# Splitting the further pass's gate/up copy, transpose, SwiGLU and down projection into two pipelined halves

A Trainium2 kernel in raw Bass, reviewed for correctness before it was run.

## The reference

~~~python
import math
import jax, jax.numpy as jnp
from jax import lax
import numpy as np
D_MODEL = 1024
BATCH = 1
SEQ = 256
DEPTH = 1
CHUNK = 64
Q_BLOCK = 128
DA_HEADS = 8
DA_HEAD_DIM = 64
SB_HEADS = 16
SB_HEAD_DIM = 64
DA_QK = DA_HEADS * DA_HEAD_DIM
DA_V = DA_HEADS * 2 * DA_HEAD_DIM
SB_W = SB_HEADS * SB_HEAD_DIM
IN_SIZES = (DA_QK, DA_QK, DA_QK, DA_QK, DA_V, SB_W, SB_W, SB_W, D_MODEL, D_MODEL)
IN_COLS = sum(IN_SIZES)
N_EXPERTS = 32
TOP_K = 4
D_EXPERT = D_MODEL
SWIGLU_LIMIT = 7.0
SWIGLU_ALPHA = 1.702
EXPERT_BLOCK = 256
EPS = 1e-6
kernel_name = "hybrid_diffattn_stickbreak_moe_adaln"
def rms_norm(x, g):
    x32 = x.astype(jnp.float32)
    y = x32 * lax.rsqrt(jnp.mean(x32 * x32, axis=-1, keepdims=True) + EPS)
    return (y * g.astype(jnp.float32)).astype(x.dtype)
def alibi_slopes(n_heads):
    return jnp.asarray([2.0 ** (-8.0 * (i + 1) / n_heads) for i in range(n_heads)], jnp.float32)
def to_qblocks(a):
    b, s, h, d = a.shape
    return a.reshape(b, s // Q_BLOCK, Q_BLOCK, h, d).transpose(1, 0, 3, 2, 4)
def from_qblocks(a):
    nb, b, h, qb, d = a.shape
    return a.transpose(1, 0, 3, 2, 4).reshape(b, nb * qb, h, d)
def differential_attention(q1, q2, k1, k2, v, lam):
    s_len = q1.shape[1]
    scale = 1.0 / math.sqrt(DA_HEAD_DIM)
    k1t = k1.astype(jnp.float32).transpose(0, 2, 1, 3)
    k2t = k2.astype(jnp.float32).transpose(0, 2, 1, 3)
    vt = v.astype(jnp.float32).transpose(0, 2, 1, 3)
    slopes = alibi_slopes(DA_HEADS)
    kpos = jnp.arange(s_len)
    def step(args):
        qa, qb, bi = args
        qpos = bi * Q_BLOCK + jnp.arange(Q_BLOCK)
        allowed = (kpos[None, :] // CHUNK) <= (qpos[:, None] // CHUNK)
        dist = jnp.abs(qpos[:, None] - kpos[None, :]).astype(jnp.float32)
        bias = -slopes[:, None, None] * dist[None]
        s1 = jnp.einsum('bhqd,bhkd->bhqk', qa, k1t) * scale + bias
        s2 = jnp.einsum('bhqd,bhkd->bhqk', qb, k2t) * scale + bias
        s1 = jnp.where(allowed, s1, -jnp.inf)
        s2 = jnp.where(allowed, s2, -jnp.inf)
        w = jax.nn.softmax(s1, axis=-1) - lam * jax.nn.softmax(s2, axis=-1)
        return jnp.einsum('bhqk,bhkd->bhqd', w, vt)
    nb = s_len // Q_BLOCK
    out = lax.map(step, (to_qblocks(q1.astype(jnp.float32)), to_qblocks(q2.astype(jnp.float32)),
                         jnp.arange(nb)))
    return from_qblocks(out)
def stick_breaking_attention(q, k, v):
    s_len = q.shape[1]
    scale = 1.0 / math.sqrt(SB_HEAD_DIM)
    kt = k.astype(jnp.float32).transpose(0, 2, 1, 3)
    vt = v.astype(jnp.float32).transpose(0, 2, 1, 3)
    kpos = jnp.arange(s_len)
    def step(args):
        qb, bi = args
        qpos = bi * Q_BLOCK + jnp.arange(Q_BLOCK)
        strict = kpos[None, :] < qpos[:, None]
        z = jnp.einsum('bhqd,bhkd->bhqk', qb, kt) * scale
        log1m = jnp.where(strict, -jax.nn.softplus(z), 0.0)
        suffix = lax.cumsum(log1m, axis=3, reverse=True) - log1m
        a = jnp.where(strict, jnp.exp(jax.nn.log_sigmoid(z) + suffix), 0.0)
        return jnp.einsum('bhqk,bhkd->bhqd', a, vt)
    nb = s_len // Q_BLOCK
    out = lax.map(step, (to_qblocks(q.astype(jnp.float32)), jnp.arange(nb)))
    return from_qblocks(out)
def token_mixer(h, layer, w_in, lam_q1, lam_k1, lam_q2, lam_k2, subln_g, w_pa, w_pb, w_o):
    b, s, _ = h.shape
    proj = h @ w_in
    offs = np.cumsum(IN_SIZES)[:-1].tolist()
    q1, q2, k1, k2, va, qs, ks, vs, ga, gb = jnp.split(proj, offs, axis=-1)
    hd = (b, s, DA_HEADS, DA_HEAD_DIM)
    lam_init = 0.8 - 0.6 * math.exp(-0.3 * layer)
    lam = (jnp.exp(jnp.sum(lam_q1.astype(jnp.float32) * lam_k1.astype(jnp.float32)))
           - jnp.exp(jnp.sum(lam_q2.astype(jnp.float32) * lam_k2.astype(jnp.float32))) + lam_init)
    oa = differential_attention(q1.reshape(hd), q2.reshape(hd), k1.reshape(hd), k2.reshape(hd),
                                va.reshape(b, s, DA_HEADS, 2 * DA_HEAD_DIM), lam)
    oa = rms_norm(oa, subln_g) * (1.0 - lam_init)
    oa = oa.reshape(b, s, DA_V).astype(h.dtype)
    sd = (b, s, SB_HEADS, SB_HEAD_DIM)
    ob = stick_breaking_attention(qs.reshape(sd), ks.reshape(sd), vs.reshape(sd))
    ob = ob.reshape(b, s, SB_W).astype(h.dtype)
    merged = jax.nn.sigmoid(ga) * (oa @ w_pa) + jax.nn.sigmoid(gb) * (ob @ w_pb)
    return merged @ w_o
def moe_ffn(h, router_w, router_b, w_gu, b_gu, w_down, b_down):
    b, s, d = h.shape
    n = b * s
    t = h.reshape(n, d)
    logits = (t @ router_w + router_b).astype(jnp.float32)
    top_val, top_idx = lax.top_k(logits, TOP_K)
    gates = jax.nn.softmax(top_val, axis=-1)
    m = n * TOP_K
    e = top_idx.reshape(m)
    tok = jnp.arange(m) // TOP_K
    wts = gates.reshape(m)
    order = jnp.argsort(e, stable=True)
    e_s = e[order]
    counts = jnp.bincount(e, length=N_EXPERTS)
    padded = ((counts + EXPERT_BLOCK - 1) // EXPERT_BLOCK) * EXPERT_BLOCK
    pad_end = jnp.cumsum(padded)
    pad_start = pad_end - padded
    grp_start = jnp.cumsum(counts) - counts
    dest = pad_start[e_s] + (jnp.arange(m) - grp_start[e_s])
    n_blocks = -(-m // EXPERT_BLOCK) + N_EXPERTS
    n_slots = n_blocks * EXPERT_BLOCK
    slot_tok = jnp.full((n_slots,), n, jnp.int32).at[dest].set(tok[order].astype(jnp.int32))
    slot_w = jnp.zeros((n_slots,), jnp.float32).at[dest].set(wts[order])
    blk_exp = jnp.minimum(jnp.searchsorted(pad_end, jnp.arange(n_blocks) * EXPERT_BLOCK, side='right'),
                          N_EXPERTS - 1)
    t_pad = jnp.concatenate([t, jnp.zeros((1, d), t.dtype)], axis=0)
    xb = t_pad[slot_tok].reshape(n_blocks, EXPERT_BLOCK, d)
    def expert_block(args):
        xe, eid = args
        gu = xe @ w_gu[eid] + b_gu[eid]
        g, u = jnp.split(gu, 2, axis=-1)
        g = jnp.minimum(g, SWIGLU_LIMIT)
        u = jnp.clip(u, -SWIGLU_LIMIT, SWIGLU_LIMIT)
        act = (u + 1.0) * (g * jax.nn.sigmoid(SWIGLU_ALPHA * g))
        return act @ w_down[eid] + b_down[eid]
    yb = lax.map(expert_block, (xb, blk_exp))
    y = (yb.reshape(n_slots, d).astype(jnp.float32) * slot_w[:, None]).astype(t.dtype)
    out = jax.ops.segment_sum(y, slot_tok, num_segments=n + 1)[:n]
    return out.reshape(b, s, d)
def setup_inputs(seed: int = 0) -> dict:
    key = jax.random.key(seed)
    ks = jax.random.split(key, 24)
    f32 = jnp.float32
    D, E, F = D_MODEL, N_EXPERTS, D_EXPERT
    nrm = lambda k, shape, s: jax.random.normal(k, shape, f32) * s
    return {
        "x": nrm(ks[0], (BATCH, SEQ, D), 1.0),
        "c": nrm(ks[1], (BATCH, D), 1.0),
        "w_ada": nrm(ks[2], (DEPTH, D, 6 * D), 0.5 * D ** -0.5),
        "b_ada": nrm(ks[3], (DEPTH, 6 * D), 0.02),
        "norm1_g": 1.0 + nrm(ks[4], (DEPTH, D), 0.02),
        "w_in": nrm(ks[5], (DEPTH, D, IN_COLS), D ** -0.5),
        "lam_q1": nrm(ks[6], (DEPTH, DA_HEAD_DIM), 0.1),
        "lam_k1": nrm(ks[7], (DEPTH, DA_HEAD_DIM), 0.1),
        "lam_q2": nrm(ks[8], (DEPTH, DA_HEAD_DIM), 0.1),
        "lam_k2": nrm(ks[9], (DEPTH, DA_HEAD_DIM), 0.1),
        "subln_g": 1.0 + nrm(ks[10], (DEPTH, 2 * DA_HEAD_DIM), 0.02),
        "w_pa": nrm(ks[11], (DEPTH, DA_V, D), DA_V ** -0.5),
        "w_pb": nrm(ks[12], (DEPTH, SB_W, D), SB_W ** -0.5),
        "w_o": nrm(ks[13], (DEPTH, D, D), D ** -0.5),
        "norm2_g": 1.0 + nrm(ks[14], (DEPTH, D), 0.02),
        "router_w": nrm(ks[15], (DEPTH, D, E), D ** -0.5),
        "router_b": nrm(ks[16], (DEPTH, E), 0.01),
        "w_gu": nrm(ks[17], (DEPTH, E, D, 2 * F), D ** -0.5),
        "b_gu": nrm(ks[18], (DEPTH, E, 2 * F), 0.02),
        "w_down": nrm(ks[19], (DEPTH, E, F, D), F ** -0.5),
        "b_down": nrm(ks[20], (DEPTH, E, D), 0.02),
        "final_g": 1.0 + nrm(ks[21], (D,), 0.02),
    }
def reference(x, c, w_ada, b_ada, norm1_g, w_in, lam_q1, lam_k1, lam_q2, lam_k2, subln_g,
              w_pa, w_pb, w_o, norm2_g, router_w, router_b, w_gu, b_gu, w_down, b_down, final_g):
    for l in range(DEPTH):
        mod = (c @ w_ada[l] + b_ada[l])[:, None, :]
        sh1, sc1, g1, sh2, sc2, g2 = jnp.split(mod, 6, axis=-1)
        h = rms_norm(x, norm1_g[l]) * (1.0 + sc1) + sh1
        x = x + g1 * token_mixer(h, l, w_in[l], lam_q1[l], lam_k1[l], lam_q2[l], lam_k2[l],
                                 subln_g[l], w_pa[l], w_pb[l], w_o[l])
        h = rms_norm(x, norm2_g[l]) * (1.0 + sc2) + sh2
        x = x + g2 * moe_ffn(h, router_w[l], router_b[l], w_gu[l], b_gu[l], w_down[l], b_down[l])
    return rms_norm(x, final_g)
_drawn_inputs = setup_inputs
def setup_inputs(seed=0):
    import zlib
    import numpy as np
    out = dict(_drawn_inputs(seed))
    spreads = {}
    factors = {'norm1_g': 3.512,
     'lam_q1': 4.032,
     'lam_k2': 8.0,
     'subln_g': 10.862,
     'b_gu': 8.0,
     'b_down': 34.804,
     'final_g': 20.578,
     'norm2_g': 3.26,
     'router_b': 4.493}
    for name, (base, spread) in spreads.items():
        noise = np.random.default_rng([zlib.crc32(name.encode()), seed]).standard_normal(out[name].shape)
        drawn = base * np.exp(spread * noise) if base else spread * noise
        out[name] = __import__('jax').numpy.asarray(drawn.astype(out[name].dtype))
    for name, factor in factors.items():
        out[name] = (out[name] * factor).astype(out[name].dtype)
    return out
~~~

## The kernel before

This version passed the check below.

Parts that the change does not touch are left out, as marked.

~~~python
import math
from contextlib import ExitStack
import concourse.bass as bass
import numpy as np
from concourse import mybir
F32 = mybir.dt.float32
I32 = mybir.dt.int32
ALU = mybir.AluOpType
ACT = mybir.ActivationFunctionType
AX = mybir.AxisListType
P = 128
D = 1024
T = 256
KT = D // P
TT = T // P
DH = 64
DAH, SBH = 8, 16
CHUNKMASK = 64
NE, TOPK = 32, 4
EPS = 1e-6
LAM_INIT = 0.8 - 0.6 * math.exp(-0.3 * 0)
FAR = 1e30
LIMIT, ALPHA = 7.0, 1.702
CW = 512
ADA = 12
ADA_COLS = 2048
ADA_PARTS = 3
GROUPS = ([("in", g) for g in range(3)]
# ... lines 29 to 32 left out
POS = {group: n for n, group in enumerate(GROUPS)}
FILL = {group: n for n, group in enumerate(group for group in GROUPS if group[0] != "ada")}
VALUES = (4, 5, 10, 11)
CAP = 64
FCAP = 32
FURTHER_BLOCKS = (T - CAP) // FCAP
PAIRS = NE // 2
TOGETHER = NE // 2
# ... lines 41 to 51 left out
def build(nc, x, c, w_ada, b_ada, norm1_g, w_in, lam_q1, lam_k1, lam_q2, lam_k2, subln_g, w_pa, w_pb, w_o,
          norm2_g, router_w, router_b, w_gu, b_gu, w_down, b_down, final_g, out):
    ctx = ExitStack()
    with ctx:
        def sb(name, shape, dt=F32):
            return ctx.enter_context(nc.sbuf_tensor(name, shape, dt))
        def sem(name):
            return ctx.enter_context(nc.semaphore(name))
# ... lines 60 to 149 left out
        bank = [ctx.enter_context(nc.psum_tensor(f"bank{n}", [P, 512], F32)) for n in range(8)]
# ... lines 151 to 283 left out
        USES = [7] * 4 + [8] * 4 + [0] * 8
        def ada_chunk(kt, a):
            chunk = down_ring[:, kt, :] if kt < 4 else gu_ring[:, 7 + kt, :]
            return chunk.rearrange("p (q n) -> p q n", q=2)[:, :, a * CW:(a + 1) * CW]
        def further_count(eng, expert):
            return eng.value_load(passes[0:1, 0, bass.ds(expert, 1)], min_val=0, max_val=FURTHER_BLOCKS)
        def further_passes(eng, expert, count, one_pass):
            with eng.If(count > 0):
                before_it = eng.value_load(passes[0:1, 1, bass.ds(expert, 1)], min_val=0, max_val=T * TOPK // FCAP)
# ... lines 293 to 298 left out
        MATRICES = ((POS["in", 12], POS["in", 13]), (POS["in", 14], POS["in", 15]),
                    (POS["pa", 0], POS["pa", 1]), (POS["pb", 0], POS["pb", 1]))
        LAST_FILL = (FILL["in", 13], FILL["in", 15], FILL["pa", 1], FILL["pb", 1])
        TURN_OAT, TURN_G1B, TURN_MERGED, TURN_G2B = 24, 28, 30, 34
        EMPTIED_HT = KT
        block = ctx.enter_context(nc.Block())
        @block.sync
        def _(sp):
            def load_gu(expert, half, j):
                first = 8 * half + 2 * j
                sp.dma_start(gu_ring[:, first:first + 2, :].rearrange("p r n -> p (r n)"),
                             w_gu[0, bass.ds(expert, 1), j * 2 * P:(j + 1) * 2 * P, :]
                             .rearrange("a (p r) n -> p (a r n)", r=2)).then_inc(slot_in[first], 16)
            def load_down(expert, a):
                sp.dma_start(down_ring[:, 2 * a:2 * a + 2, :].rearrange("p s n -> p (s n)"),
                             w_down[0, bass.ds(expert, 1), a * 4 * P:(a + 1) * 4 * P, :]
                             .rearrange("a (p r) n -> p (a r n)", r=4)).then_inc(down_in[a], 16)
            def load_group_chunk(n, h):
                w, g = GROUPS[n]
# ... lines 318 to 436 left out
        def _(pool):
# ... lines 438 to 442 left out
            own.then(nc.gpsimd.memset(ident[:], 0.0))
            tri(ident[:], 1.0, ALU.not_equal, 0, -1, 1).then_inc(consts, 1)
            nc.gpsimd.iota(dist[:, 0:128], pattern=[[-1, 128]], base=0, channel_multiplier=1,
                           allow_small_or_imprecise_dtypes=True).then_inc(consts, 1)
# ... lines 447 to 465 left out
        def _(act):
            own = Order(act, act_own)
            A = nc.scalar.activation
# ... lines 469 to 485 left out
            def copy_rows(part_):
                act.wait_ge(ada_summed, part_)
                A(rows[part_], bank[5][:, :], ACT.Copy).then_inc(rows_ready, 1)
            act.wait_ge(ada_first, 1)
            A(rows[0][:, 0:T], bank[5][:, 0:T], ACT.Copy).then_inc(rows_ready, 1)
            for kt in range(KT):
                if kt % 4 == 0:
# ... lines 493 to 495 left out
                A(hT[:, kt, :], bank[kt // 2][:, (kt % 2) * T:(kt % 2 + 1) * T], ACT.Identity,
                  scale=a1[:, kt:kt + 1], bias=mod[:, M_SH1 + kt:M_SH1 + kt + 1]).then_inc(emptied, 1)
            def value_copy(branch, n):
                act.wait_ge(product_done, 6 * branch + (1, 3, 5, 5)[n])
# ... lines 500 to 502 left out
            def empty(g, h, turn):
# ... lines 504 to 510 left out
                dst = qkT[:, branch, 4 * n + 2 * h:4 * n + 2 * h + 2, :].rearrange("p b t -> p (b t)")
                A(dst, src, ACT.Copy, scale=DH ** -0.5 if n < 2 else 1.0).then_inc(emptied, 1)
            def differential(s):
                if s < DAH:
# ... lines 515 to 522 left out
                if s >= 3:
                    h = s - 3
                    act.wait_ge(wT_done, h + 1)
                    if h >= 2:
                        act.wait_ge(pv_done, h - 1)
                    A(da_wT[:, h % 2, :], bank[6][:, 0:384], ACT.Copy).then_inc(wT_ready, 1)
            for g in range(12):
                for h in range(2):
# ... lines 531 to 538 left out
            A(osq[:], osq[:], ACT.Sqrt).then_inc(root_ready, 1)
            nc.scalar.preload_act_table(ACT.Sigmoid)
            def keep_and_stop(h):
                act.wait_ge(z_done, h + 1)
                if h >= 2:
                    act.wait_ge(sba_ready, h - 1)
                z = bank[2 + h % 4][:, 0:384]
                A(sb_q[:, h % 2, :], z, ACT.Sigmoid, scale=-1.0).then_inc(beta_ready, 1)
                if h >= 3:
                    act.wait_ge(sbaT_done, h - 2)
                A(sb_s[:, h % 3, :], z, ACT.Sigmoid).then_inc(sigma_ready, 1)
            def turned(h):
                act.wait_ge(sbaT_done, h + 1)
                if h >= 3:
                    act.wait_ge(sbpv_done, h - 2)
                A(sb_a[:, h % 3, :], bank[2 + h % 4][:, 0:384], ACT.Copy).then_inc(sbaT_ready, 1)
            def matrix_copy(m, n):
                act.wait_ge(product_done, 12 + 6 * m + (1, 3, 4, 4)[n])
                tt, half = ((0, 0), (1, 1), (0, 1), (1, 0))[n]
                A(gate_and_branch[m][:, tt, half * CW:(half + 1) * CW], bank[((0, 1, 0, 0), (2, 3, 2, 2))[m == 3][n]][:, :],
                  ACT.Copy).then_inc(m_copied, 1)
            def gate_sigmoid(m, tt):
                act.wait_ge(parts_added, 10 + 5 * m + 5)
                A(gate_and_branch[m][:, tt, :], gate_and_branch[m][:, tt, :], ACT.Sigmoid).then_inc(sigmoid_ready, 1)
            def oaT_copy(n):
                act.wait_ge(rowsT_done, n + 1)
                A(oaT[:, 2 * n:2 * n + 2, :].rearrange("p k t -> p (k t)"), bank[1][:, :], ACT.Copy,
                  scale=nsub[:, 0:1]).then_inc(emptied, 1)
            for s in range(28):
                for n in {12: (0,), 13: (1, 2), 14: (3,)}.get(s, ()):
# ... lines 569 to 573 left out
                if s == 20:
                    for n in range(2):
                        act.wait_ge(gains_done, n + 1)
                        A(g1b[:, n * 512:(n + 1) * 512], bank[6 + n][:, :], ACT.Copy).then_inc(emptied, 1)
                if s % 2 == 0 and 2 <= s < SBH + 2:
                    turned(s - 2)
# ... lines 580 to 583 left out
            for tt in range(TT):
                for a in range(2):
                    act.wait_ge(rowsT_done, 5 + tt)
                    A(mergedT[:, 4 * a:4 * a + 4, tt * P:(tt + 1) * P],
                      bank[(6, 4)[tt] + a][:, :].rearrange("p (k t) -> p k t", k=4), ACT.Copy).then_inc(emptied, 1)
            for tt in range(TT):
                act.wait_ge(xT_done, 5 + 2 * tt)
                A(x1T[:, 0:4, tt * P:(tt + 1) * P], bank[(2, 0)[tt]][:, :].rearrange("p (k t) -> p k t", k=4), ACT.Copy
                  ).then_inc(x1T_low, 1)
                act.wait_ge(x1_ready, 2 * tt + 2)
# ... lines 594 to 596 left out
            for tt in range(TT):
                act.wait_ge(top_ready, tt + 1)
                A(r_b[:, tt, :], lg[:, tt, :], ACT.Exp, bias=small[:, tt:tt + 1]).then_inc(gexp_ready, 1)
            act.wait_ge(gains_done, 3)
            A(g2b, bank[6][:, :], ACT.Copy).then_inc(emptied, 1)
            def copy_back(item):
                act.wait_ge(back_done, item + 2)
                A(back[:], bank[5][:, 0:T], ACT.Copy).then_inc(back_ready, 1)
            def by_pairs(columns):
                return columns.rearrange("s (b p r) -> s b r p", p=P, r=2)
            def by_fours(columns):
                return columns.rearrange("s (p j) -> s j p", j=4)
            def in_blocks(columns):
                return columns.rearrange("s (j p) -> s j p", p=P)
            def copy_taken(item):
                act.wait_ge(taken_done, item + 1)
                A(x_raw.rearrange("s (b r p) -> s b r p", b=2, r=2), by_pairs(bank[4][:, :]), ACT.Copy).then_inc(xraw_ready, 1)
            def expert(item):
                count = further_count(act, item)
                act.wait_ge(g_done, item + 1)
                A(in_blocks(g_raw), by_fours(bank[0][:, :]), ACT.Copy).then_inc(raw_ready, 1)
                act.wait_ge(gmin_ready, item + 1)
                A(sig, g_sb, ACT.Sigmoid, scale=ALPHA).then_inc(sig_ready, 1)
                act.wait_ge(gu_used, item * 8 + 8)
                A(in_blocks(u_raw), by_fours(bank[1][:, :]), ACT.Copy).then_inc(raw_ready, 1)
                copy_taken(item + 1)
                copy_back(item)
                further_passes(act, item, count, further)
                act.wait_ge(first_half_in, 16)
            def further(b, k):
                act.wait_ge(f_taken, k + 1)
                A(in_blocks(f_x), bank[1][:, 0:2 * P].rearrange("s (p r) -> s r p", r=2), ACT.Copy).then_inc(f_xraw, 1)
                act.wait_ge(f_back_done, k + 1)
                A(f_back, bank[5][:, 0:T], ACT.Copy).then_inc(f_back_ready, 1)
                act.wait_ge(f_gu_done, k + 2)
                A(in_blocks(g_raw), by_fours(bank[0][:, :]), ACT.Copy).then_inc(f_raw, 1)
                act.wait_ge(f_gmin, k + 1)
                A(sig[:, :, :, 0:FCAP], g_sb[:, :, :, 0:FCAP], ACT.Sigmoid, scale=ALPHA).then_inc(f_sig, 1)
            copy_taken(0)
            copy_back(-1)
            act.wait_ge(passes_ready, 1)
            nc.scalar.preload_act_table(ACT.Sigmoid)
            with act.Fori(0, NE) as n:
                expert(n)
            A(small[:, 0:1], stat[:, 4:5], ACT.Sqrt)
            def final_root(tt):
                act.wait_ge(ms_ready, 5 + tt)
                A(stat[:, 4 + tt:5 + tt], stat[:, 2 + tt:3 + tt], ACT.Sqrt, scale=1.0 / D).then_inc(root_ready, 1)
            for n in range(4):
                tt, half = n // 2, slice(n % 2 * 512, (n % 2 + 1) * 512)
                act.wait_ge(given_added, NE * 4 + n + 1)
                A(xn[:, 1, half] if tt else scratch[:, half], xres[:, tt, half], ACT.Square, accum_out=osq[:, n:n + 1]
                  ).then_inc(sq_done, 1)
                if n == 2:
                    final_root(0)
            final_root(1)
        @block.vector
        def _(dve):
            own = Order(dve, dve_own)
            V = nc.vector
            def root_mean(n, tiles_done):
                dve.wait_ge(sq_done, 2 * tiles_done)
                V.tensor_scalar(stat[:, 2:4], stat[:, 0:2], 1.0 / D, EPS, ALU.mult, ALU.add).then_inc(ms_ready, 1)
                dve.wait_ge(root_ready, n)
                own.then(V.reciprocal(stat[:, 6:8], stat[:, 4:6]))
            dve.wait_ge(vecT_done, 1)
            V.tensor_copy(vec[:], bank[7][:, 0:R_END]).then_inc(vec_ready, 1)
            dve.wait_ge(vec_ready, 1)
            V.tensor_tensor(lam[:, 3:4], vec[:, R_LQ:R_LQ + 1], vec[:, R_LK:R_LK + 1], ALU.mult).then_inc(vec_ready, 1)
            V.tensor_scalar(nsub[:], vec[:, R_SUB:R_SUB + 1], 1.0 - LAM_INIT, None, ALU.mult).then_inc(vec_ready, 1)
            dve.wait_ge(pairsT_done, 1)
            by_pairs = bank[5][:, 0:24].rearrange("p (r n) -> p r n", r=2)
# ... lines 669 to 675 left out
            for tt in range(TT):
                V.tensor_scalar(xn[:, tt, :], xres[:, tt, :], stat[:, 6 + tt:7 + tt], None, ALU.mult
                                ).then_inc(xn_ready, 1)
            dve.wait_ge(lam_exp, 2)
            own.then(V.tensor_tensor(lam[:, 2:3], lam[:, 1:2], lam[:, 0:1], ALU.subtract))
            own.then(V.tensor_scalar(lam[:, 2:3], lam[:, 2:3], -LAM_INIT, None, ALU.add))
            dve.wait_ge(consts, 4)
            own.then(V.scalar_tensor_tensor(dist[:], dist[:], -1.0, dist[:], op0=ALU.mult, op1=ALU.max))
            V.memset(dist[0:64, 64:128], FAR)
            own.then(V.memset(dist[0:64, 128 + 192:384], FAR))
# ... lines 686 to 694 left out
            for kt in range(KT):
                dve.wait_ge(ada_late[kt], 16)
                c_col = vec[:, R_C + kt:R_C + kt + 1]
                if kt == 0:
                    last = V.tensor_scalar(summed, ada_chunk(kt, 1), c_col, None, ALU.mult)
                else:
                    dve.wait_ge(ada_second, kt)
# ... lines 702 to 767 left out
            SPAN = [slice(0, 128), slice(128, 384)]
# ... lines 769 to 787 left out
            for s in range(DAH + 4):
# ... lines 789 to 792 left out
                if s < DAH:
                    m = s % 2
                    for i in range(2):
# ... lines 796 to 802 left out
                        for t in range(TT):
                            V.tensor_reduce(smax[:, i, 2 * m + t:2 * m + t + 1], da_s[:, i, m, SPAN[t]], AX.X,
                                            ALU.max, negate=True).then_inc(max_ready, 1)
                if s >= 4:
                    h = s - 4
# ... lines 808 to 995 left out
            def route(tt):
# ... lines 997 to 999 left out
                own.then(V.max(top8[:, tt, :], lg[:, tt, :]))
                V.tensor_scalar(small[:, tt:tt + 1], top8[:, tt, 0:1], -1.0, None, ALU.mult).then_inc(top_ready, 1)
                own.then(V.memset(top8[:, tt, TOPK:8], 3.0e38))
                own.then(V.match_replace(r_a[:, tt, :], top8[:, tt, :], lg[:, tt, :], -3.0e38))
# ... lines 1004 to 1042 left out
            dve.wait_ge(counts_done, 1)
            own.then(V.tensor_scalar(over[:, 0:FURTHER_BLOCKS], pass_start[0:NE, 0:FURTHER_BLOCKS], bank[0][0:NE, 0:1], None, ALU.is_lt))
            V.tensor_reduce(over[:, FURTHER_BLOCKS:FURTHER_BLOCKS + 1], over[:, 0:FURTHER_BLOCKS], AX.X, ALU.add
                            ).then_inc(over_ready, 1)
# ... lines 1047 to 1054 left out
            def pick(item):
                for tt in range(TT):
                    last = V.tensor_scalar(onehot[:, tt, :], iota[:], r1[:, tt, bass.ds(item, 1)], None, ALU.is_equal)
                    if tt == 0:
                        own.then(last)
                last.then_inc(onehot_ready, 1)
            def take(item):
                dve.wait_ge(takenT_done, item + 1)
                for a in range(2):
                    part, ks = xT[:, :, a, :], slice(4 * a, 4 * a + 4)
                    own.then(V.tensor_tensor(part, blocks(6)[:, :, a, :], each(a2[:, ks]), ALU.mult))
                    V.tensor_tensor(part, part, each(mod[:, M_SH2 + 4 * a:M_SH2 + 4 * a + 4]), ALU.add
# ... lines 1067 to 1074 left out
            own.then(V.tensor_copy(passes_f[:].rearrange("p a e -> p (a e)"), bank[3][0:1, 0:2 * NE]))
            V.tensor_scalar(passes[:, 2, :], passes_f[:, 1, :], 1.0, None, ALU.add)
            V.tensor_copy(passes[:, 0:2, :], passes_f[:]).then_inc(passes_ready, 1)
            take(0)
# ... lines 1079 to 1081 left out
            def add_given(item):
                for n in range(4):
                    tt, half = n // 2, n % 2
                    cols = slice(half * 512, (half + 1) * 512)
                    dve.wait_ge(given_done, item * 4 + (n + 5))
                    V.tensor_tensor(xres[:, tt, cols], xres[:, tt, cols], bank[4 + n][:, :], ALU.add
                                    ).then_inc(given_added, 1)
            def further_pick(expert, first, made):
                for tt in range(TT):
                    V.tensor_scalar(f_pick[:, tt, :], iota[:, 0:FCAP], first,
                                    r1[:, tt, bass.ds(expert, 1)], ALU.add, ALU.is_equal).then_inc(f_onehot, 1)
                dve.wait_ge(f_onehot, made * 2 + 2)
                for tt in range(TT):
                    V.tensor_scalar(f_gates[:, tt, :, :].rearrange("p a (k s) -> p (a k) s", k=2),
                                    f_pick[:, tt, :].unsqueeze(1).to_broadcast([P, 4, FCAP]),
                                    gates[:, tt, bass.ds(expert, 1)], None, ALU.mult).then_inc(f_gated, 1)
            def expert(item):
                bias = bgu[:, bass.ds(item, 1), :].rearrange("p e r -> p (e r)")
                dve.wait_ge(back_ready, item + 1)
                for tt in range(TT):
                    for a in range(2):
                        last = V.tensor_scalar(gated[:, tt, a, :], iota[:], r1[:, tt, bass.ds(item, 1)],
                                               gates[:, tt, bass.ds(item, 1)], ALU.is_equal, ALU.mult)
                        if 2 * tt + a < 3:
                            own.then(last)
                last.then_inc(gated_ready, 1)
                pick(item + 1)
                add_given(item - 1)
                count = further_count(dve, item)
                before_it = dve.value_load(passes[0:1, 1, bass.ds(item, 1)], min_val=0, max_val=T * TOPK // FCAP)
                further_pick(item, pass_start[:, 0:1], item + before_it)
                dve.wait_ge(gT_done, item + 1)
                own.then(V.tensor_tensor(g_sb, blocks(2), wide(bias[:, 0:8]), ALU.add))
                V.tensor_scalar(g_sb, g_sb, LIMIT, None, ALU.min).then_inc(gmin_ready, 1)
                dve.wait_ge(gmin_ready, item + 1)
                dve.wait_ge(sig_ready, item + 1)
                own.then(V.tensor_tensor(sig, sig, g_sb, ALU.mult))
                dve.wait_ge(uT_done, item + 1)
                for a, js in ((0, slice(0, 2)), (0, slice(2, 4)), (1, slice(0, 4))):
                    n = js.stop - js.start
                    u = u_sb[:, js, a, :]
                    u_bias = bias[:, 8 + 4 * a + js.start:8 + 4 * a + js.stop].unsqueeze(2).to_broadcast([P, n, CAP])
                    own.then(V.tensor_tensor(u, blocks(3)[:, js, a, :], u_bias, ALU.add))
                    own.then(V.tensor_scalar(u, u, LIMIT, -LIMIT, ALU.min, ALU.max))
                    V.scalar_tensor_tensor(act_sb[:, js, a, :], u, 1.0, sig[:, js, a, :], op0=ALU.add, op1=ALU.mult
                                           ).then_inc(act_ready, 1)
                further_passes(dve, item, count, lambda b, k: further(item, b, k))
                take(item + 1)
                dve.wait_ge(down_used, item * 2 + 2)
                V.tensor_tensor(y_sb, bank[7][:, :], g2b, ALU.mult).then_inc(y_ready, 1)
            further_own = Order(dve, f_own)
            FURTHER = 2 + 1 + 1 + 1 + 2
            def further(expert, b, k):
                f = further_own
                dve.wait_ge(f_mark, k + 1)
                f.start_at(k * FURTHER)
                bias = bgu[:, bass.ds(expert, 1), :].rearrange("p e r -> p (e r)")
                def by_rows(t):
                    return t.rearrange("p (a j) -> p j a", a=2).unsqueeze(3).to_broadcast([P, 4, 2, FCAP])
                def by_quarters(t):
                    return t.rearrange("p (q c) -> p c q", c=2).unsqueeze(3).to_broadcast([P, 2, 4, FCAP])
                taken = bank[6][:, 0:KT * FCAP].rearrange("p (c q s) -> p c q s", c=2, q=4)
                raw = bank[2][:, :].rearrange("p (j f s) -> p j f s", j=4, f=4)
                g, u, sg = g_sb[:, :, :, 0:FCAP], u_sb[:, :, :, 0:FCAP], sig[:, :, :, 0:FCAP]
                dve.wait_ge(act_ready, expert * 3 + 3)
                dve.wait_ge(f_takenT, k + 1)
                for c_ in range(2):
                    f.then(V.tensor_tensor(f_xT[:, c_], taken[:, c_], by_quarters(a2[:, :])[:, c_], ALU.mult))
                    V.tensor_tensor(f_xT[:, c_], f_xT[:, c_], by_quarters(mod[:, M_SH2:M_SH2 + 8])[:, c_], ALU.add
                                    ).then_inc(f_xT_ready, 1)
                further_pick(expert, pass_start[:, bass.ds(b + 1, 1)], expert + k + 1)
                dve.wait_ge(f_guT_done, k + 1)
                f.then(V.tensor_tensor(g, raw[:, :, 0:2, :], by_rows(bias[:, 0:8]), ALU.add))
                V.tensor_scalar(g, g, LIMIT, None, ALU.min).then_inc(f_gmin, 1)
                f.then(V.tensor_tensor(u, raw[:, :, 2:4, :], by_rows(bias[:, 8:16]), ALU.add))
                f.then(V.tensor_scalar(u, u, LIMIT, -LIMIT, ALU.min, ALU.max))
                dve.wait_ge(f_gmin, k + 1)
                dve.wait_ge(f_sig, k + 1)
                for a in range(2):
                    f.then(V.tensor_tensor(sg[:, :, a, :], sg[:, :, a, :], g[:, :, a, :], ALU.mult))
                    V.scalar_tensor_tensor(f_act_sb[:, :, a, :], u[:, :, a, :], 1.0, sg[:, :, a, :],
                                           op0=ALU.add, op1=ALU.mult).then_inc(f_act, 1)
                assert f.steps == FURTHER
                dve.wait_ge(f_down_done, k + 1)
                V.tensor_tensor(f_y, bank[7][:, :], g2b, ALU.mult).then_inc(f_y_ready, 1)
                for n in range(4):
                    tt, half = n // 2, n % 2
                    cols = slice(half * 512, (half + 1) * 512)
                    dve.wait_ge(f_given, k * 4 + (n + 1))
                    V.tensor_tensor(xres[:, tt, cols], xres[:, tt, cols], bank[n][:, :], ALU.add).then_inc(f_added, 1)
                dve.wait_ge(f_added, k * 4 + 4)
                V.memset(small[:, 7:8], 0.0).then_inc(f_mark, 1)
            PER = 3 + 1 + 1 + 1 + 2 * 3 + 2
            start = own.steps
            dve.wait_ge(passes_ready, 1)
            V.memset(small[:, 7:8], 0.0).then_inc(f_mark, 1)
            V.memset(small[:, 6:7], 0.0).then_inc(f_gu_done, 1)
            with dve.Fori(0, NE) as n:
                own.start_at(n * PER + start)
                expert(n)
                assert own.steps == PER
            add_given(NE - 1)
            dve.wait_ge(fg_in, 16)
            for tt in range(TT):
                dve.wait_ge(sq_done, 6 + 2 * tt)
                V.scalar_tensor_tensor(stat[:, 2 + tt:3 + tt], osq[:, 2 * tt:2 * tt + 1], D * EPS, osq[:, 2 * tt + 1:2 * tt + 2],
                                       op0=ALU.add, op1=ALU.add).then_inc(ms_ready, 1)
                dve.wait_ge(root_ready, 5 + tt)
                V.reciprocal(stat[:, 6 + tt:7 + tt], stat[:, 4 + tt:5 + tt]).then_inc(rec_ready, 1)
                dve.wait_ge(rec_ready, tt + 1)
                V.scalar_tensor_tensor(xres[:, tt, :], xres[:, tt, :], stat[:, 6 + tt:7 + tt], fgb,
                                       op0=ALU.mult, op1=ALU.mult).then_inc(out_ready, 1)
        @block.tensor
        def _(pe):
            M = nc.tensor.matmul
            pe.wait_ge(consts, 2)
            pe.wait_ge(small_in, 9 * 16)
            nc.tensor.transpose(bank[7][:, 0:R_END], vt, ident[0:R_END, 0:R_END]).then_inc(vecT_done, 1)
            pe.wait_ge(pairs_in, 32)
            for r in range(2):
                last = nc.tensor.transpose(bank[5][:, 12 * r:12 * r + 12], vt_pairs[:, r:2 * P:2], ident[0:12, 0:12])
            last.then_inc(pairsT_done, 1)
            pe.wait_ge(vec_ready, 2)
# ... lines 1205 to 1220 left out
            def ada_columns(part_):
                pe.wait_ge(rows_ready, part_ + 1)
                for q in (0, 2):
                    in_pairs = 4 * part_ + q in (M_SH2 // 4, M_SC2 // 4)
                    for blk in range(4):
                        cols = slice(16 * part_ + 4 * q + blk, 16 * part_ + 4 * q + blk + 5, 4)
                        first = 2 * P * (blk // 2) + blk % 2
                        block_rows = rows[part_][:, first:first + 2 * P - 1:2] if in_pairs else rows[part_][:, blk * P:(blk + 1) * P]
                        last = M(bank[7][:, cols], block_rows, first_of[:, q:q + 2], start=True, stop=True)
                last.then_inc(cols_done, 1)
            pe.wait_ge(vec_ready, 4)
            def keep_busy(count, b):
                for _ in range(count):
                    M(bank[b][:, 0:P], ident[:], ones[:], start=True, stop=True, skip_group_check=True)
            for kt in range(6):
                pe.wait_ge(ada_in[kt], 16)
                ada_products(kt, ada_chunk(kt, 0))
                if kt >= 3:
                    keep_busy(1, 6)
            def transpose_x(kts):
                for kt in kts:
                    for tt in range(TT):
                        last = nc.tensor.transpose(bank[kt // 2][:, (kt % 2) * T + tt * P:(kt % 2) * T + (tt + 1) * P],
                                                   xn[:, tt, kt * P:(kt + 1) * P], ident[:])
                    if kt % 2:
                        last.then_inc(xT_done, 1)
# ... lines 1247 to 1252 left out
            last.then_inc(ada_first, 1)
            keep_busy(1, 6)
            pe.wait_ge(rows_ready, 1)
            for blk in range(2):
# ... lines 1257 to 1261 left out
            def take_turn(turn):
                pe.wait_ge(emptied, EMPTIED_HT + max(0, turn - 1))
                return bank[turn % 2]
            def project(g, h, b, turn):
# ... lines 1266 to 1350 left out
            def project_rows(g, a, blocks=((0, 0), (0, 1), (1, 0), (1, 1))):
                wait_group(pe, POS["in", g], a)
                for h in range(2):
                    dst = bank[((0, 1), (4, 6))[g][h]]
                    for b in range(2):
                        if (h, b) not in blocks:
                            continue
                        for kt in range(4 * a, 4 * a + 4):
                            if g == 0 and h == 0 and b == 0:
                                pe.wait_ge(emptied, max(2, kt + 1))
                            last = M(dst[:, b * T:(b + 1) * T],
                                     group_chunk(POS["in", g], a)[:, kt % 4, (2 * h + b) * P:(2 * h + b + 1) * P],
# ... lines 1363 to 1605 left out
            def transposes(b, src):
                for j in range(4):
                    last = nc.tensor.transpose(bank[b][:, j * P:(j + 1) * P], src[:, j * P:(j + 1) * P], ident[:])
                return last
            def take_transposed(item):
                pe.wait_ge(xraw_ready, item + 1)
                transposes(6, x_raw).then_inc(takenT_done, 1)
            def way_back(item):
                pe.wait_ge(gated_ready, item + 2)
                for tt in range(TT):
                    last = nc.tensor.transpose(bank[5][:, tt * P:(tt + 1) * P],
                                               gated[:, tt, :, :].rearrange("p a s -> p (a s)"), ident[:])
                last.then_inc(back_done, 1)
            def give(item):
                pe.wait_ge(y_ready, item + 2)
                pe.wait_ge(back_ready, item + 2)
                for n in range(4):
                    tt, a = n // 2, n % 2
                    rows_ = slice(64 * a, 64 * a + 64)
                    M(bank[4 + n][:, :], back[rows_, tt * P:(tt + 1) * P], y_sb[rows_, :], start=True, stop=True
                      ).then_inc(given_done, 1)
            def expert(item, half, fills):
                count = further_count(pe, item)
                pe.wait_ge(xTe_ready, item + 1)
# ... lines 1630 to 1651 left out
                pe.wait_ge(raw_ready, item * 2 + 1)
                transposes(2, g_raw).then_inc(gT_done, 1)
                gate_up(KT - 2, (2, 3))
                gate_up(KT - 1, (2, 3))
# ... lines 1656 to 1662 left out
                for kt in range(KT):
# ... lines 1664 to 1667 left out
                    if kt % 4 == 0:
                        pe.wait_ge(down_in[kt // 4], item * 16 + 16)
                    for a in range(2):
                        last = M(bank[7][64 * a:64 * a + 64, :], act_sb[:, kt % 4, kt // 4, :],
                                 down_ring[:, kt // 2, (kt % 2) * D + a * 512:(kt % 2) * D + (a + 1) * 512],
                                 start=kt == 0, stop=kt == KT - 1, skip_group_check=True)
                    if kt % 4 == 3:
                        last.then_inc(down_used, 1)
            def further(expert, half, fills, k):
                pe.wait_ge(f_mark, k + 1)
                pe.wait_ge(f_onehot, (expert + k) * 2 + 2)
                for tt in range(TT):
                    for q in range(4):
                        last = M(bank[1][FCAP * q:FCAP * (q + 1), 0:2 * P], f_pick[:, tt, :],
                                 xn[:, tt, q * 2 * P:(q + 1) * 2 * P], start=tt == 0, stop=tt == TT - 1,
                                 skip_group_check=True)
                last.then_inc(f_taken, 1)
                pe.wait_ge(f_gated, (expert + k) * 2 + 2)
                pe.wait_ge(back_ready, expert + 2)
                for tt in range(TT):
                    last = nc.tensor.transpose(bank[5][:, tt * P:(tt + 1) * P],
                                               f_gates[:, tt, :, :].rearrange("p a s -> p (a s)"), ident[:])
                last.then_inc(f_back_done, 1)
                pe.wait_ge(f_xraw, k + 1)
                for c in range(2):
                    last = nc.tensor.transpose(bank[6][:, c * P:(c + 1) * P], f_x[:, c * P:(c + 1) * P], ident[:])
                last.then_inc(f_takenT, 1)
                for kt in (0, 2, 4, 6, 1, 3, 5, 7):
                    if kt < 2:
                        pe.wait_ge(f_xT_ready, k * 2 + (kt + 1))
                    for f in range(4):
                        last = M(bank[0][FCAP * f:FCAP * (f + 1), :], f_xT[:, kt % 2, kt // 2, :],
                                 gu_ring[:, 8 * half + kt, f * 512:(f + 1) * 512],
                                 start=kt == 0, stop=kt == KT - 1, skip_group_check=True)
                last.then_inc(f_gu_done, 1)
                pe.wait_ge(f_raw, k + 1)
                transposes(2, g_raw).then_inc(f_guT_done, 1)
                keep_busy(7, 4)
                pe.wait_ge(y_ready, expert + 1)
                for kt in range(KT):
                    if kt % 4 == 0:
                        pe.wait_ge(f_act, k * 2 + (1 + kt // 4))
                        pe.wait_ge(down_in[kt // 4], expert * 16 + 16)
                    for a in range(2):
                        row = 64 * a + FCAP * (kt % 2)
                        last = M(bank[7][row:row + FCAP, :], f_act_sb[:, kt % 4, kt // 4, :],
                                 down_ring[:, kt // 2, (kt % 2) * D + a * 512:(kt % 2) * D + (a + 1) * 512],
                                 start=kt < 2, stop=kt >= KT - 2, skip_group_check=True)
                last.then_inc(f_down_done, 1)
                pe.wait_ge(f_back_ready, k + 1)
                pe.wait_ge(f_y_ready, k + 1)
                for n in range(4):
                    tt, a = n // 2, n % 2
                    rows_ = slice(64 * a, 64 * a + 64)
                    M(bank[n][:, :], f_back[rows_, tt * P:(tt + 1) * P], f_y[rows_, :], start=True, stop=True
                      ).then_inc(f_given, 1)
            take(0, (0,), early=True)
            keep_busy(3, 7)
            rank(1)
            for tt in range(TT):
                last = M(bank[0][0:NE, 0:1], sel[:, tt, :], ones[:, 0:1], start=tt == 0, stop=tt == TT - 1)
            last.then_inc(counts_done, 1)
            keep_busy(2, 7)
            take(0, (1,))
            pe.wait_ge(over_ready, 1)
            M(bank[3][0:1, 0:NE], over[:, FURTHER_BLOCKS:FURTHER_BLOCKS + 1], ident[0:NE, 0:NE], start=True, stop=True)
            M(bank[3][0:1, NE:2 * NE], over[:, FURTHER_BLOCKS:FURTHER_BLOCKS + 1], before[0:NE, 0:NE], start=True, stop=True).then_inc(passes_done, 1)
            pe.wait_ge(emptied, EMPTIED_HT + TURN_G2B + 1)
            take_transposed(0)
            way_back(-1)
            keep_busy(2, 7)
            pe.wait_ge(passes_ready, 1)
            with pe.Fori(0, PAIRS) as n:
                for half in range(2):
                    expert(n * 2 + half, half, n + 1)
            give(NE - 1)
_INS = ["x", "c", "w_ada", "b_ada", "norm1_g", "w_in", "lam_q1", "lam_k1", "lam_q2", "lam_k2", "subln_g", "w_pa", "w_pb",
        "w_o", "norm2_g", "router_w", "router_b", "w_gu", "b_gu", "w_down", "b_down", "final_g"]
def kernel(**inputs):
# ... lines 1747 to 1750 left out
    for name in _INS:
        a = np.ascontiguousarray(inputs[name])
        arrays[f"in_{name}"] = a
        args.append(nc.dram_tensor(f"in_{name}", a.shape, mybir.dt.from_np(a.dtype), kind="ExternalInput").ap())
    args.append(nc.dram_tensor("out", (1, T, D), F32, kind="ExternalOutput").ap())
# ... lines 1756 to 1758 left out
~~~

## The change

The further pass, which serves tokens beyond an expert's first 64 slots, ran its gate/up copy-out, transposes, clamping and sigmoid as whole-bank steps, with the tensor engine kept busy in between. The change cuts this chain into two halves by the index `j`. ScalarE copies half 1 while TensorE transposes half 0, VectorE starts on a half once its two transposes are done, and the down projection starts on contraction blocks 0, 1, 4 and 5 as soon as the first half of the activation exists. Semaphores count two per pass, and fewer filler matmuls are needed.

~~~diff
--- before.py
+++ after.py
@@ -628,11 +628,15 @@
                 A(in_blocks(f_x), bank[1][:, 0:2 * P].rearrange("s (p r) -> s r p", r=2), ACT.Copy).then_inc(f_xraw, 1)
                 act.wait_ge(f_back_done, k + 1)
                 A(f_back, bank[5][:, 0:T], ACT.Copy).then_inc(f_back_ready, 1)
                 act.wait_ge(f_gu_done, k + 2)
-                A(in_blocks(g_raw), by_fours(bank[0][:, :]), ACT.Copy).then_inc(f_raw, 1)
-                act.wait_ge(f_gmin, k + 1)
-                A(sig[:, :, :, 0:FCAP], g_sb[:, :, :, 0:FCAP], ACT.Sigmoid, scale=ALPHA).then_inc(f_sig, 1)
+                for n in range(2):
+                    A(in_blocks(g_raw)[:, 2 * n:2 * n + 2, :], by_fours(bank[0][:, :])[:, 2 * n:2 * n + 2, :], ACT.Copy
+                      ).then_inc(f_raw, 1)
+                for n in range(2):
+                    act.wait_ge(f_gmin, k * 2 + (n + 1))
+                    A(sig[:, 2 * n:2 * n + 2, :, 0:FCAP], g_sb[:, 2 * n:2 * n + 2, :, 0:FCAP], ACT.Sigmoid, scale=ALPHA
+                      ).then_inc(f_sig, 1)
             copy_taken(0)
             copy_back(-1)
             act.wait_ge(passes_ready, 1)
             nc.scalar.preload_act_table(ACT.Sigmoid)
@@ -1129,9 +1133,9 @@
                 take(item + 1)
                 dve.wait_ge(down_used, item * 2 + 2)
                 V.tensor_tensor(y_sb, bank[7][:, :], g2b, ALU.mult).then_inc(y_ready, 1)
             further_own = Order(dve, f_own)
-            FURTHER = 2 + 1 + 1 + 1 + 2
+            FURTHER = 2 + 2 * 4
             def further(expert, b, k):
                 f = further_own
                 dve.wait_ge(f_mark, k + 1)
                 f.start_at(k * FURTHER)
@@ -1149,18 +1153,19 @@
                     f.then(V.tensor_tensor(f_xT[:, c_], taken[:, c_], by_quarters(a2[:, :])[:, c_], ALU.mult))
                     V.tensor_tensor(f_xT[:, c_], f_xT[:, c_], by_quarters(mod[:, M_SH2:M_SH2 + 8])[:, c_], ALU.add
                                     ).then_inc(f_xT_ready, 1)
                 further_pick(expert, pass_start[:, bass.ds(b + 1, 1)], expert + k + 1)
-                dve.wait_ge(f_guT_done, k + 1)
-                f.then(V.tensor_tensor(g, raw[:, :, 0:2, :], by_rows(bias[:, 0:8]), ALU.add))
-                V.tensor_scalar(g, g, LIMIT, None, ALU.min).then_inc(f_gmin, 1)
-                f.then(V.tensor_tensor(u, raw[:, :, 2:4, :], by_rows(bias[:, 8:16]), ALU.add))
-                f.then(V.tensor_scalar(u, u, LIMIT, -LIMIT, ALU.min, ALU.max))
-                dve.wait_ge(f_gmin, k + 1)
-                dve.wait_ge(f_sig, k + 1)
-                for a in range(2):
-                    f.then(V.tensor_tensor(sg[:, :, a, :], sg[:, :, a, :], g[:, :, a, :], ALU.mult))
-                    V.scalar_tensor_tensor(f_act_sb[:, :, a, :], u[:, :, a, :], 1.0, sg[:, :, a, :],
+                for n in range(2):
+                    js = slice(2 * n, 2 * n + 2)
+                    dve.wait_ge(f_guT_done, k * 2 + (n + 1))
+                    f.then(V.tensor_tensor(g[:, js], raw[:, js, 0:2, :], by_rows(bias[:, 0:8])[:, js], ALU.add))
+                    V.tensor_scalar(g[:, js], g[:, js], LIMIT, None, ALU.min).then_inc(f_gmin, 1)
+                    f.then(V.tensor_tensor(u[:, js], raw[:, js, 2:4, :], by_rows(bias[:, 8:16])[:, js], ALU.add))
+                    f.then(V.tensor_scalar(u[:, js], u[:, js], LIMIT, -LIMIT, ALU.min, ALU.max))
+                    dve.wait_ge(f_gmin, k * 2 + (n + 1))
+                    dve.wait_ge(f_sig, k * 2 + (n + 1))
+                    f.then(V.tensor_tensor(sg[:, js], sg[:, js], g[:, js], ALU.mult))
+                    V.scalar_tensor_tensor(f_act_sb[:, js], u[:, js], 1.0, sg[:, js],
                                            op0=ALU.add, op1=ALU.mult).then_inc(f_act, 1)
                 assert f.steps == FURTHER
                 dve.wait_ge(f_down_done, k + 1)
                 V.tensor_tensor(f_y, bank[7][:, :], g2b, ALU.mult).then_inc(f_y_ready, 1)
@@ -1699,16 +1704,21 @@
                         last = M(bank[0][FCAP * f:FCAP * (f + 1), :], f_xT[:, kt % 2, kt // 2, :],
                                  gu_ring[:, 8 * half + kt, f * 512:(f + 1) * 512],
                                  start=kt == 0, stop=kt == KT - 1, skip_group_check=True)
                 last.then_inc(f_gu_done, 1)
-                pe.wait_ge(f_raw, k + 1)
-                transposes(2, g_raw).then_inc(f_guT_done, 1)
-                keep_busy(7, 4)
+                for j in range(4):
+                    if j % 2 == 0:
+                        pe.wait_ge(f_raw, k * 2 + (1 + j // 2))
+                    last = nc.tensor.transpose(bank[2][:, j * P:(j + 1) * P], g_raw[:, j * P:(j + 1) * P], ident[:])
+                    if j % 2 == 1:
+                        last.then_inc(f_guT_done, 1)
+                keep_busy(4, 4)
                 pe.wait_ge(y_ready, expert + 1)
-                for kt in range(KT):
-                    if kt % 4 == 0:
-                        pe.wait_ge(f_act, k * 2 + (1 + kt // 4))
-                        pe.wait_ge(down_in[kt // 4], expert * 16 + 16)
+                for n in range(2):
+                    pe.wait_ge(down_in[n], expert * 16 + 16)
+                for kt in (0, 1, 4, 5, 2, 3, 6, 7):
+                    if kt in (0, 2):
+                        pe.wait_ge(f_act, k * 2 + (1 + kt // 2))
                     for a in range(2):
                         row = 64 * a + FCAP * (kt % 2)
                         last = M(bank[7][row:row + FCAP, :], f_act_sb[:, kt % 4, kt // 4, :],
                                  down_ring[:, kt // 2, (kt % 2) * D + a * 512:(kt % 2) * D + (a + 1) * 512],
~~~

## The check

The check is the build for the chip, then a run in the instruction-level simulator with its race detector on. The run must end, and the outputs must be finite and agree with the reference within bounds. The ways it can end:

A. it passes
B. a data race: two accesses to the same memory (SBUF, PSUM or DRAM) that nothing orders, a PSUM bank conflict among them
C. a semaphore race: a wait that different increments can meet, or an increment or clear that is not ordered with a wait and can change what the wait sees
D. deadlock or hang: instructions wait on each other for ever, whether the build finds the cycle, the simulator stops, or the run times out
E. NaN or inf turns up in an output or on the way
F. wrong values: finite, but they differ from the reference by more than the check allows
G. a read of memory that was never written or still holds another tile's data, or an access out of bounds
H. the build refuses the kernel: no space, an operand or instruction that the hardware rules do not allow, or a check of the builder such as low-precision accumulation
I. the chip stops the program with an error

## The review, before the run

**Semaphore counts.** `f_raw`, `f_gmin`, `f_sig` and `f_guT_done` now rise by two per pass. The visible waits follow: `k * 2 + (n + 1)` on ScalarE and VectorE, and `k * 2 + (1 + j // 2)` on TensorE at j = 0 and 2. `f_act` was already two per pass, and its waits at kt = 0 and kt = 2 ask for `2k+1` and `2k+2`. Each of these semaphores has one visible incrementing engine, so no foreign increment meets a wait.

**Order steps.** `FURTHER = 2 + 2 * 4` is 10. Two `f.then` calls come from the `f_xT` loop. Each half adds four: g add, u add, u clamp, sg product. The assert and `start_at(k * FURTHER)` agree.

**Deadlock.** ScalarE issues both copies before it waits on `f_gmin`. VectorE half 0 needs only transposes 0 and 1. ScalarE's first sigmoid needs only VectorE half 0. Moving both `down_in` waits earlier is harmless, because the loads they wait for need nothing from this pass. No cycle is visible.

**SBUF halves.**
- `g_raw`: ScalarE writes columns 256..511 while TensorE reads columns 0..255, which are disjoint.
- `g_sb`, `sig`, `u_sb`, `f_act_sb`: the halves split on the j dimension and are disjoint.
- Across passes, `f_gu_done >= k+2` and the `f_mark` chain through `f_down_done` protect reuse, as before.

**Down projection.** The order is (0, 1, 4, 5, 2, 3, 6, 7). Rows are `64 * a + FCAP * (kt % 2)`. kt = 0 and 1 carry `start` and come first in their quadrants; kt = 6 and 7 carry `stop` and come last. Blocks 0, 1, 4, 5 have `kt % 4` in {0, 1}, which is exactly activation half 0. Only the summation order changes.

**Shapes.** `raw[:, js, 0:2, :]`, `by_rows(...)[:, js]` and `g[:, js]` are all [128, 2, 2, 32]. Three free dimensions were already used in the old g add.

**PSUM bank 2, the place that deserves the least trust.** Previously `transposes(2, g_raw).then_inc(f_guT_done, 1)` signalled only after all four transposes, so VectorE read a bank that TensorE had finished with.

Now the first `f_guT_done` increment is on transpose j = 1. TensorE then waits only for `f_raw >= 2k+2`, which comes from ScalarE's second copy, and writes `bank[2][:, 256:512]`. Meanwhile VectorE passes `dve.wait_ge(f_guT_done, k * 2 + 1)` and reads `raw[:, 0:2, 0:2, :]`, then `raw[:, 0:2, 2:4, :]`, which is `bank[2][:, 0:256]`.

Nothing makes transposes 2 and 3 wait for those reads, and nothing makes the reads wait for transposes 2 and 3. The columns are disjoint, but bank, partitions and quadrants are the same.

The Trainium skill's PSUM page says that two engines on one bank and quadrant at once collide even at disjoint columns, and that the guard must be by bank rather than by address. ScalarE's second copy runs right behind the first, so its signal should arrive about when transposes 0 and 1 end. The overlap is therefore likely in time as well as unordered.

The rest of the visible kernel avoids this pattern. The main expert puts gate in bank 2 and up in bank 3, `give` uses one bank per quarter, and `keep_busy` fills other banks.

**Does it run?** The path needs an expert with more than 64 of the 256 tokens. The mean is 32. Attention and the shift give tokens a common component that skews the router, so some expert very probably exceeds 64.

**What could save it.** A detector that compares PSUM by byte address only, or data that never triggers a further pass, would let this pass.

Chances: A 0.20, B 0.72, C 0.02, D 0.02, E 0.005, F 0.015, G 0.005, H 0.01, I 0.005.

Forecast: B

## The result

The version failed with a data race.

~~~text
PsumBankConflict: PSUM bank conflict (core 0): DVE READ(bank2) and the earlier PE WRITE(bank2) both use PSUM bank 2, partitions 0-31, and nothing orders them: the earlier instruction is PE instruction #2688 and engine DVE is only synchronized with PE instructions through #2686. Two engines may not access one 2048-byte PSUM bank within the same 32-partition quadrant at the same time, reads included and whether or not their bytes overlap (here partitions 0-127 on PE and 0-127 on DVE): the bank is one single-ported RAM per partition and the hardware does not arbitrate. On trn2 the NEFF runs to completion and NRT reports TRAINIUM_NC_ERROR_TYPE_PSUM_COLLISION (NRT_EXEC_COMPLETED_WITH_ERR, code 1004), a colliding read can return corrupted data and a colliding Activation or DVE write is mostly dropped; measured for every pairing of a PE write, an Activation read or write and a DVE read or write in one block, clean across quadrants and across banks. Order the two with a semaphore wait, or put them on different banks. (neuron-cc's scheduler fences such pairs, in a pass concourse does not run; Tile serializes the accesses to each PSUM bank.)
Prior Instruction I-3903 :  PE Matmult out=[dt.float32@bank2_set+384:[[512, 128], [1, 128]]] in=[dt.float32@ident_set:[[128, 128], [1, 128]], dt.float32@scratch_set+3456:[[5120, 128], [1, 128]]] start_tensor_calc=True stop_tensor_calc=True is_transpose=True tile_size=(128, 128) tile_position=(0, 0)  update:S[f_guT_done]++1
Current Instruction I-2173 : DVE TensorTensor wait:S[f_guT_done]>=R[DVE_tmp_2170] out=[dt.float32@scratch_set+512:[[5120, 128], [64, 4], [1, 32]]] in=[dt.float32@bank2_set:[[512, 128], [128, 2], [1, 64]], dt.float32@bgu_set:R[DVE_tmp_2039][[512, 128], [1, 2], [4, 2], [0, 32]]] op=AluOpType.add  update:S[f_own]++1
~~~

## The repair

A later version passed the same check. Against the failing version:

~~~diff
--- before.py
+++ after.py
@@ -1148,21 +1148,21 @@
                 raw = bank[2][:, :].rearrange("p (j f s) -> p j f s", j=4, f=4)
                 g, u, sg = g_sb[:, :, :, 0:FCAP], u_sb[:, :, :, 0:FCAP], sig[:, :, :, 0:FCAP]
                 dve.wait_ge(act_ready, expert * 3 + 3)
                 dve.wait_ge(f_takenT, k + 1)
                 for c_ in range(2):
                     f.then(V.tensor_tensor(f_xT[:, c_], taken[:, c_], by_quarters(a2[:, :])[:, c_], ALU.mult))
                     V.tensor_tensor(f_xT[:, c_], f_xT[:, c_], by_quarters(mod[:, M_SH2:M_SH2 + 8])[:, c_], ALU.add
                                     ).then_inc(f_xT_ready, 1)
                 further_pick(expert, pass_start[:, bass.ds(b + 1, 1)], expert + k + 1)
+                dve.wait_ge(f_guT_done, k + 1)
                 for n in range(2):
                     js = slice(2 * n, 2 * n + 2)
-                    dve.wait_ge(f_guT_done, k * 2 + (n + 1))
                     f.then(V.tensor_tensor(g[:, js], raw[:, js, 0:2, :], by_rows(bias[:, 0:8])[:, js], ALU.add))
                     V.tensor_scalar(g[:, js], g[:, js], LIMIT, None, ALU.min).then_inc(f_gmin, 1)
                     f.then(V.tensor_tensor(u[:, js], raw[:, js, 2:4, :], by_rows(bias[:, 8:16])[:, js], ALU.add))
                     f.then(V.tensor_scalar(u[:, js], u[:, js], LIMIT, -LIMIT, ALU.min, ALU.max))
                     dve.wait_ge(f_gmin, k * 2 + (n + 1))
                     dve.wait_ge(f_sig, k * 2 + (n + 1))
                     f.then(V.tensor_tensor(sg[:, js], sg[:, js], g[:, js], ALU.mult))
                     V.scalar_tensor_tensor(f_act_sb[:, js], u[:, js], 1.0, sg[:, js],
                                            op0=ALU.add, op1=ALU.mult).then_inc(f_act, 1)
@@ -1703,20 +1703,19 @@
                     for f in range(4):
                         last = M(bank[0][FCAP * f:FCAP * (f + 1), :], f_xT[:, kt % 2, kt // 2, :],
                                  gu_ring[:, 8 * half + kt, f * 512:(f + 1) * 512],
                                  start=kt == 0, stop=kt == KT - 1, skip_group_check=True)
                 last.then_inc(f_gu_done, 1)
                 for j in range(4):
                     if j % 2 == 0:
                         pe.wait_ge(f_raw, k * 2 + (1 + j // 2))
                     last = nc.tensor.transpose(bank[2][:, j * P:(j + 1) * P], g_raw[:, j * P:(j + 1) * P], ident[:])
-                    if j % 2 == 1:
-                        last.then_inc(f_guT_done, 1)
+                last.then_inc(f_guT_done, 1)
                 keep_busy(4, 4)
                 pe.wait_ge(y_ready, expert + 1)
                 for n in range(2):
                     pe.wait_ge(down_in[n], expert * 16 + 16)
                 for kt in (0, 1, 4, 5, 2, 3, 6, 7):
                     if kt in (0, 2):
                         pe.wait_ge(f_act, k * 2 + (1 + kt // 2))
                     for a in range(2):
                         row = 64 * a + FCAP * (kt % 2)
~~~

## Which parts matter

Each of these was run through the same check:

- only the part of the repair at lines 1157 to 1159 (from `for n in range(2):`) of the failing version: failed with a data race, as before
- only the part of the repair at lines 1712 to 1713 (from `if j % 2 == 1:`) of the failing version: deadlocked ("DeadlockException: Deadlock detected! / simulate(): machine quiescent with 38 timeline(s) still parked — deadlock: /   core 0 I-1148: parked on SemWait { wait: SyncWait { sync_type: semaphore, id: 243, ant_name: Some("f_gmin"), wait_mode: sem_ge_reg, wait_value: None, wait_reg: Some("Activation_tmp_1145") }, receive_overhead_ns: 8 }")

## Why

**Where the fault is.** The change made TensorE announce bank 2 when it was half written. In `further`, transposes j = 0 and 1 write `bank[2][:, 0:256]`. Under `if j % 2 == 1:`, the line `last.then_inc(f_guT_done, 1)` fires after j = 1. Transposes j = 2 and 3 then write `bank[2][:, 256:512]`, held back only by the `f_raw` wait on ScalarE's second copy.

VectorE, at n = 0, passes `dve.wait_ge(f_guT_done, k * 2 + (n + 1))` on that first increment. It then reads `raw[:, js, 0:2, :]` for j = 0 and 1 from the same bank. Nothing orders this read against transposes j = 2 and 3. The columns are disjoint, but the bank and the partitions (0-127 on both sides) are the same.

**How the message follows.** The prior instruction writes `bank2_set+384`. Since 384 is 3 × 128, it is the transpose j = 3, and its `update:S[f_guT_done]++1` agrees. The current instruction reads `bank2_set` at no offset with `[128, 2], [1, 64]` and has `op=AluOpType.add`, so it is the gate add of n = 0. The tool says VectorE is synchronized with PE only through #2686, while the write is #2688. That matches the wait being met by the transpose two earlier, j = 1. Before the change, the single increment followed all four transposes.

By the same code, j = 2, and the read in the `u` add of n = 0, lack the order too. The tool reports one pair only.

**What the repair does.** It has two parts, and both are needed.
- On TensorE, `last.then_inc(f_guT_done, 1)` moves out of the loop, so one increment comes after j = 3.
- On VectorE, one `dve.wait_ge(f_guT_done, k + 1)` stands before the loop over n, matching one increment per pass.

The VectorE part alone still raced. With two increments per pass, the first pass's wait for 1 is still met by j = 1. By the counts, later waits would be met earlier still: at k = 1 the wait for 2 is already met by the first pass.

The TensorE part alone deadlocked. The counts explain it. In pass k = 0 VectorE passes n = 0 on value 1, then reaches its n = 1 wait for 2, which stands before the second `f_gmin` and `f_act` increments. ScalarE, at `act.wait_ge(f_gmin, k * 2 + (n + 1))` with n = 1, waits for VectorE; the tool shows a waiter parked on `f_gmin`. The missing `f_guT_done` increment lies in TensorE's next pass. That is behind TensorE's wait at kt = 2 for `f_act` of 2, which VectorE would signal only after the wait it is stuck at.

**Cure or silence.** This is a cure. All four writes now precede the reads. The later write to bank 2 in the same pass, `M(bank[n][:, :], f_back...)`, waits for `f_y_ready`, which VectorE signals after those reads. The cost is that VectorE no longer starts between the transposes.

**Not involved.** The halved copies (`f_raw`), the halved sigmoids (`f_gmin`, `f_sig`), `FURTHER = 2 + 2 * 4`, the contraction order `(0, 1, 4, 5, 2, 3, 6, 7)` and `keep_busy(4, 4)` all stay in the passing version. Putting the second half's transposes in another free bank might keep the overlap (not run).

**Not settled.** The tool reports missing order. No run shows whether the two accesses would overlap in time, or how many values would be wrong.

## On a chip

It can do harm on a chip if the two accesses overlap in time. The Trainium skill's page "PSUM — Partial Sum Buffer" records that a TensorE write beside a VectorE read in one bank and quadrant, disjoint columns included, ends the run with status 1004 and mostly gives the reader wrong data. That the accesses can overlap rests on the code, which leaves them unordered; no timing or hardware run of this kernel is shown.

## The review in hindsight

The review named the fault and chose the right letter. The deciding step was to ask what the moved increment no longer covered: "Nothing makes transposes 2 and 3 wait for those reads, and nothing makes the reads wait for transposes 2 and 3." It then judged the pair by bank and quadrant, not by the disjoint columns. The tool's pair, the write at `bank2_set+384` and the gate add at `bank2_set`, is one of those it described.

One step went further than its evidence: "The overlap is therefore likely in time as well as unordered." No durations were worked out, and the verdict does not need them, because the tool objects to the missing order alone.

The review also left open whether a further pass would run at all and argued it from the router's skew. The report, which points at `further` code, shows that at least one did. The count checks held up: the repair keeps the `f_raw`, `f_gmin`, `f_sig` and `f_act` counts, the order steps and the new contraction order, and passes.

## What to carry to other kernels

When a step is split so that a consumer can start on its first half, check which PSUM bank the producer's second half writes. Disjoint columns of one bank do not separate two engines; check that waits order the producer's last write before the reads and the reads before its next write, or that the two engines are on different banks or quadrants. When the number of increments per pass changes, change the producer and every wait together: here one side alone left the race, and the other side alone deadlocked.
